# A change to a kernel

A Trainium2 kernel in Tile. Each change is traced through the code before it is run; then its result is given, and at the end why.

## The reference

~~~python
import jax, jax.numpy as jnp
from jax import lax
import numpy as np
D_MODEL = 1024
BATCH = 1
SEQ = 1024
DEPTH = 1
D_MIX = D_MODEL
D_POOL = D_MIX // 2
D_LRU = D_MIX - D_POOL
POOL_WINDOWS = (2, 4, 8, 16)
N_POOL_GROUPS = len(POOL_WINDOWS)
POOL_GROUP_WIDTH = D_POOL // N_POOL_GROUPS
LRU_HEADS = 8
LRU_BLOCK = D_LRU // LRU_HEADS
CONV_WIDTH = 4
LRU_C = 8.0
D_FF = 4 * D_MODEL
PLE_DIM = 256
RMS_EPS = 1e-6
D_IN_PROJ = D_POOL + D_LRU + D_LRU
kernel_name = "hybrid_pool_rglru_block"
def rms_norm(x, g):
    xf = x.astype(jnp.float32)
    y = xf * lax.rsqrt(jnp.mean(xf * xf, axis=-1, keepdims=True) + RMS_EPS)
    return (y * g.astype(jnp.float32)).astype(x.dtype)
def multiscale_pool_mixer(u, pool_w, pool_b, pool_scale):
    B, S, _ = u.shape
    ug = u.reshape(B, S, N_POOL_GROUPS, POOL_GROUP_WIDTH).astype(jnp.float32)
    csum = jnp.cumsum(ug, axis=1)
    t = jnp.arange(S)
    outs = []
    for g, w in enumerate(POOL_WINDOWS):
        c = csum[:, :, g]
        c_lag = jnp.pad(c, ((0, 0), (w, 0), (0, 0)))[:, :S]
        count = jnp.minimum(t + 1, w).astype(jnp.float32)
        outs.append((c - c_lag) / count[None, :, None] - ug[:, :, g])
    d = jnp.stack(outs, axis=2).astype(u.dtype)
    y = jnp.einsum('bsgc,gcd->bsgd', d, pool_w) + pool_b
    return y.reshape(B, S, D_POOL) * pool_scale
def causal_depthwise_conv(u, w, b):
    S = u.shape[1]
    upad = jnp.pad(u, ((0, 0), (CONV_WIDTH - 1, 0), (0, 0)))
    y = b
    for k in range(CONV_WIDTH):
        y = y + upad[:, k:k + S] * w[k]
    return y
def _linear_recurrence_combine(c1, c2):
    a1, b1 = c1
    a2, b2 = c2
    return a1 * a2, a2 * b1 + b2
def rg_lru(u, gate_a_w, gate_a_b, gate_x_w, gate_x_b, lru_L):
    B, S, W = u.shape
    uh = u.reshape(B, S, LRU_HEADS, LRU_BLOCK)
    r = jax.nn.sigmoid(jnp.einsum('bshi,hij->bshj', uh, gate_a_w) + gate_a_b).reshape(B, S, W)
    i = jax.nn.sigmoid(jnp.einsum('bshi,hij->bshj', uh, gate_x_w) + gate_x_b).reshape(B, S, W)
    log_a = LRU_C * r.astype(jnp.float32) * jax.nn.log_sigmoid(lru_L.astype(jnp.float32))
    a = jnp.exp(log_a)
    mult = jnp.sqrt(-jnp.expm1(2.0 * log_a))
    is_first = (jnp.arange(S) == 0)[None, :, None]
    mult = jnp.where(is_first, 1.0, mult)
    b = mult * (i * u).astype(jnp.float32)
    _, h = lax.associative_scan(_linear_recurrence_combine, (a, b), axis=1)
    return h.astype(u.dtype)
def setup_inputs(seed: int = 0) -> dict:
    key = jax.random.key(seed)
    ks = jax.random.split(key, 24)
    f32 = jnp.float32
    nrm = lambda k, shape, scale: jax.random.normal(k, shape, f32) * scale
    gain = lambda k, shape: 1.0 + 0.05 * jax.random.normal(k, shape, f32)
    L = DEPTH
    rad = jnp.sqrt(jax.random.uniform(ks[12], (L, D_LRU), f32, 0.9 ** 2, 0.999 ** 2))
    lru_L = jnp.log(rad) - jnp.log1p(-rad)
    return {
        "x": jax.random.normal(ks[0], (BATCH, SEQ, D_MODEL), f32),
        "p": jax.random.normal(ks[1], (DEPTH, BATCH, SEQ, PLE_DIM), f32),
        "norm_mix_g": gain(ks[2], (L, D_MODEL)),
        "w_in": nrm(ks[3], (L, D_MODEL, D_IN_PROJ), D_MODEL ** -0.5),
        "pool_w": nrm(ks[4], (L, N_POOL_GROUPS, POOL_GROUP_WIDTH, POOL_GROUP_WIDTH), POOL_GROUP_WIDTH ** -0.5),
        "pool_b": nrm(ks[5], (L, N_POOL_GROUPS, POOL_GROUP_WIDTH), 0.01),
        "pool_scale": gain(ks[6], (L, D_POOL)),
        "conv_w": nrm(ks[7], (L, CONV_WIDTH, D_LRU), CONV_WIDTH ** -0.5),
        "conv_b": nrm(ks[8], (L, D_LRU), 0.01),
        "gate_a_w": nrm(ks[9], (L, LRU_HEADS, LRU_BLOCK, LRU_BLOCK), LRU_BLOCK ** -0.5),
        "gate_a_b": nrm(ks[10], (L, LRU_HEADS, LRU_BLOCK), 0.01),
        "gate_x_w": nrm(ks[11], (L, LRU_HEADS, LRU_BLOCK, LRU_BLOCK), LRU_BLOCK ** -0.5),
        "gate_x_b": nrm(ks[13], (L, LRU_HEADS, LRU_BLOCK), 0.01),
        "lru_L": lru_L,
        "w_out": nrm(ks[14], (L, D_MIX, D_MODEL), D_MIX ** -0.5),
        "norm_mlp_g": gain(ks[15], (L, D_MODEL)),
        "w_up": nrm(ks[16], (L, D_MODEL, D_FF), D_MODEL ** -0.5),
        "w_down": nrm(ks[17], (L, D_FF, D_MODEL), D_FF ** -0.5),
        "norm_ple_g": gain(ks[18], (L, D_MODEL)),
        "w_ple_gate": nrm(ks[19], (L, D_MODEL, D_MODEL), D_MODEL ** -0.5),
        "b_ple_gate": nrm(ks[20], (L, D_MODEL), 0.01),
        "w_ple_proj": nrm(ks[21], (L, PLE_DIM, D_MODEL), PLE_DIM ** -0.5),
        "norm_final_g": gain(ks[22], (D_MODEL,)),
    }
def reference(x, p, norm_mix_g, w_in, pool_w, pool_b, pool_scale, conv_w, conv_b,
              gate_a_w, gate_a_b, gate_x_w, gate_x_b, lru_L, w_out, norm_mlp_g,
              w_up, w_down, norm_ple_g, w_ple_gate, b_ple_gate, w_ple_proj, norm_final_g):
    h = x
    for l in range(DEPTH):
        z = rms_norm(h, norm_mix_g[l])
        proj = z @ w_in[l]
        u_pool = proj[..., :D_POOL]
        u_lru = proj[..., D_POOL:D_POOL + D_LRU]
        u_gate = proj[..., D_POOL + D_LRU:]
        y_pool = multiscale_pool_mixer(u_pool, pool_w[l], pool_b[l], pool_scale[l])
        xb = causal_depthwise_conv(u_lru, conv_w[l], conv_b[l])
        y_lru = rg_lru(xb, gate_a_w[l], gate_a_b[l], gate_x_w[l], gate_x_b[l], lru_L[l])
        y_lru = y_lru * jax.nn.gelu(u_gate)
        h = h + jnp.concatenate([y_pool, y_lru], axis=-1) @ w_out[l]
        z = rms_norm(h, norm_mlp_g[l])
        h = h + jnp.square(jax.nn.relu(z @ w_up[l])) @ w_down[l]
        z = rms_norm(h, norm_ple_g[l])
        gate = jax.nn.sigmoid(z @ w_ple_gate[l] + b_ple_gate[l])
        h = h + gate * (p[l] @ w_ple_proj[l])
    return rms_norm(h, norm_final_g)
_drawn_inputs = setup_inputs
def setup_inputs(seed=0):
    import zlib
    import numpy as np
    out = dict(_drawn_inputs(seed))
    spreads = {}
    factors = {'pool_b': 8.0,
     'conv_b': 6.399,
     'gate_a_b': 64.0,
     'gate_x_b': 64.0,
     'norm_ple_g': 23.814,
     'b_ple_gate': 200.0}
    for name, (base, spread) in spreads.items():
        noise = np.random.default_rng([zlib.crc32(name.encode()), seed]).standard_normal(out[name].shape)
        drawn = base * np.exp(spread * noise) if base else spread * noise
        out[name] = __import__('jax').numpy.asarray(drawn.astype(out[name].dtype))
    for name, factor in factors.items():
        out[name] = (out[name] * factor).astype(out[name].dtype)
    return out
~~~

## The kernel

This version passes the check below. Parts that the changes do not touch are left out, as marked.

~~~python
from contextlib import ExitStack
import concourse.bass as bass
import concourse.tile as tile
from concourse import mybir
from concourse._compat import with_exitstack
F32 = mybir.dt.float32
F32R = mybir.dt.float32r
AF = mybir.ActivationFunctionType
ALU = mybir.AluOpType
P = 128
S = 1024
D = 1024
DFF = 4096
HALF = 512
EPS = 1e-6
WARM = 17
LATER = ((), (0, 1), (2, 3), (4, 5), (6, 7), (), ())
LAST_POOL = (3, 6)
GROUPS = (slice(0, 512), slice(512, 768), slice(768, 1024))
NT = D // P
ORDER = ((0, 1, 2, 3, 4, 5, 6, 7), (2, 3, 4, 5, 6, 7, 0, 1), (0, 1, 4, 5, 6, 7, 2, 3))
FETCH = ((0, 1, 2, 3), (0, 1), (2, 3))
NLRU = 4
# ... lines 24 to 32 stand in the diff
for _name, _w in (
    ("g_mix", 8), ("g_mlp", 8), ("g_ple", 8), ("g_fin", 8), ("pool_b", 4), ("pool_s", 4),
    ("conv_w", 16), ("conv_b", 4), ("ga_b", 4), ("gx_b", 4), ("lru_l", 4), ("b_ple", 8),
):
    COLS[_name] = _n
    _n += _w
NVEC = _n
@with_exitstack
def block_kernel(
    ctx: ExitStack,
    tc: tile.TileContext,
    xT: bass.AP,
    pT: bass.AP,
    vec: bass.AP,
    w_lru: bass.AP,
    w_in: bass.AP,
    pool_w: bass.AP,
    gates: bass.AP,
    w_out: bass.AP,
    w_up: bass.AP,
    w_down: bass.AP,
    w_gate: bass.AP,
    w_proj: bass.AP,
    outT: bass.AP,
):
    nc = tc.nc
    pool = ctx.enter_context(tc.tile_pool(name="pool", bufs=1))
    wp = ctx.enter_context(tc.tile_pool(name="wp", bufs=2))
    pp = ctx.enter_context(tc.tile_pool(name="pp", bufs=2, space=bass.MemoryType.PSUM))
    pd = ctx.enter_context(tc.tile_pool(name="pd", bufs=4, space=bass.MemoryType.PSUM))
    def fixed(name, dt):
        return pool.tile([P, S], dt, name=name)
    h_all = pool.tile([P, NT, S], F32, name="h")
# ... lines 66 to 80 stand in the diff
        if one or len(turn) % 2 == 1:
            return [(slice(0, S), banks(name))]
        return [(hs, bank(f"{name}_{hs.start}")) for hs in HALVES]
    def f32(ap):
        return ap.bitcast(F32)
    def col(name, i):
        c = COLS[name] + i
        return vecs[:, c : c + 1]
    def split(src, hi, lo, g=None, eng=None):
        if g is None:
            nc.scalar.activation(hi, src, AF.Copy)
            (eng or nc.vector).tensor_tensor(lo, src, f32(hi), ALU.subtract)
# ... lines 93 to 145 stand in the diff
    def small_weights(name, raw):
        hi, lo = HL[:, 2], HL[:, 3]
        split(raw, hi, lo)
        return hi, lo
    def mm(parts, whi, wlo, zhi, zlo, first, last):
        outs = [
            (slice(hs.start + n, hs.start + min(n + HALF, w)), ps[:, n : min(n + HALF, w)])
            for hs, ps in parts
            for w in (hs.stop - hs.start,)
            for n in range(0, w, HALF)
        ]
        for w, z in ((whi, zhi), (whi, zlo), (wlo, zhi)):
            for hs, ps in outs:
                nc.tensor.matmul(
                    ps, w, z[:, hs],
                    start=first and z is zhi and w is whi,
                    stop=last and w is wlo,
                )
    def kblk(t, k):
        return t[:, k * P : (k + 1) * P]
# ... lines 166 to 172 left out
    nc.scalar.activation(eps, ones_f[:, :1], AF.Copy, scale=EPS)
# ... lines 174 to 177 left out
    class Norm:
        def __init__(self, name, acc, tmp, eng=None):
            self.name, self.acc, self.tmp = name, acc, tmp
            self.eng = eng or nc.vector
            self.n = {}
        def add(self, t, hs=slice(0, S)):
            n = self.n.get(hs.start, 0)
            if n == 0:
                nc.scalar.activation(self.acc[:, hs], t[:, hs], AF.Square)
            else:
                sq = self.tmp[n % len(self.tmp)][:, hs]
                nc.scalar.activation(sq, t[:, hs], AF.Square)
                self.eng.tensor_tensor(self.acc[:, hs], self.acc[:, hs], sq, ALU.add)
            self.n[hs.start] = n + 1
        def sums(self, halves=HALVES):
            parts = []
            for hs in halves:
                n = hs.stop - hs.start
                j = (hs.start // HALF) % 2
                hi, lo = HL[:, 2 * j, :n], HL[:, 2 * j + 1, :n]
                o = bank(f"{self.name}_ps{hs.start}")[:, :n]
                nc.vector.tensor_copy(hi, self.acc[:, hs])
                nc.vector.tensor_tensor(lo, self.acc[:, hs], f32(hi), ALU.subtract)
                nc.tensor.matmul(o, ones, hi, start=True, stop=False)
                nc.tensor.matmul(o, ones, lo, start=False, stop=True)
                parts.append((hs, o))
            return parts
        def sums_of(self, hs, squares):
            o = bank(f"{self.name}_ps{hs.start}")[:, : hs.stop - hs.start]
            for n, sq in enumerate(squares):
                nc.tensor.matmul(o, ones_f, sq, start=n == 0, stop=n == len(squares) - 1)
            return [(hs, o)]
        def rstd(self, out, parts=None):
            for hs, o in parts or self.sums():
                nc.scalar.activation(out[:, hs], o, AF.Sqrt, bias=eps, scale=1.0 / D)
                nc.vector.reciprocal(out[:, hs], out[:, hs])
    norm = Norm("n0", T[0], T[1:3], nc.gpsimd)
    ps_l = [psum(f"ps_l{o}") for o in range(3)]
    for _ in range(WARM):
        nc.tensor.matmul(ps_l[2][0][1][:, :P], ones, ones, start=True, stop=True)
    for k in range(NT):
        for hs in HALVES if k == 0 else (slice(0, S),):
            nc.sync.dma_start(H[k][:, hs], xT[k * P : (k + 1) * P, hs])
            split(H[k][:, hs], A[k][0][:, hs], A[k][1][:, hs], col("g_mix", k))
            if hs.start == 0:
                if k == 0:
                    ask()
                elif k == 1:
                    ask()
                whi, wlo = weights() if k else asked.pop(0)
        norm.add(H[k])
        if k == NT - 1:
            norm.rstd(R)
        for o in range(3):
            mm(ps_l[o], kblk(whi, o), kblk(wlo, o), *A[k], k == 0, k == NT - 1)
    nc.gpsimd.memset(T[5], 0.0)
    rv = T[5].rearrange("p (n a t c) -> p n a t c", n=2, a=2, t=2)
    for pair in range(2):
        for a in range(2):
            for par in range(2):
                r = slice(64 * par, 64 * par + 64)
                nc.sync.dma_start(rv[r, pair, a, :, r], gates[pair, a, par])
# ... lines 240 to 242 left out
    neg, e, s, s2, poly, cpos, cneg = (sp[:, i] for i in range(7))
    nc.vector.tensor_scalar_mul(neg, lv, -1.0)
    nc.vector.tensor_tensor(e, lv, neg, ALU.max)
    nc.scalar.activation(e, e, AF.Exp, scale=-1.0)
    nc.vector.tensor_scalar_add(s, e, 2.0)
    nc.vector.reciprocal(s, s)
    nc.vector.tensor_tensor(s, s, e, ALU.mult)
# ... lines 250 to 258 left out
    def project(i):
        whi, wlo = weights()
        ps = psum(f"ps_i{i}")
        for k in range(NT):
            mm(ps, kblk(whi, k), kblk(wlo, k), *A[k], k == 0, k == NT - 1)
        return ps
    def normed(dst, parts):
        for hs, ps in parts:
            nc.vector.tensor_tensor(dst[:, hs], ps, R[:, hs], ALU.mult)
    def conv(o, ps):
        u, xb = (H[6], T[4])[o % 2], H[o]
        normed(u, ps)
        nc.scalar.activation(
            xb, u, AF.Identity, bias=col("conv_b", o), scale=col("conv_w", 4 * o + TAPS - 1)
        )
        for j in range(1, TAPS):
            nc.vector.scalar_tensor_tensor(
                xb[:, j:], u[:, : S - j], col("conv_w", 4 * o + TAPS - 1 - j), xb[:, j:],
                ALU.mult, ALU.add,
            )
        split(xb, *B[4 + o])
    LSETS = ((H[4], H[5], H[6]), (H[7], T[3], T[4]))
    gate_w, mix_w = {}, {}
    def ask_gates(pair):
        gate_w[pair] = small_weights(f"gw{pair}", T[5][:, pair * HALF : (pair + 1) * HALF])
    def ask_mix():
        raw = wp.tile([P, S], F32, tag="raw", name="pw_raw")[:, :HALF]
        nc.sync.dma_start(raw, pool_w)
        mix_w[0] = small_weights("pw", raw)
    def lru_gates(pair):
        hi, lo = gate_w[pair]
        for t in range(2):
            o = 2 * pair + t
            ct, rt, _ = LSETS[t]
            for a, (dst, b) in enumerate(((rt, "ga_b"), (ct, "gx_b"))):
                ps = psum(f"ps_g{a}{o}")
                mm(ps, kblk(hi, 2 * a + t), kblk(lo, 2 * a + t), *B[4 + o], True, True)
                for hs, part in ps:
                    nc.scalar.activation(dst[:, hs], part, AF.Sigmoid, bias=col(b, o))
            nc.gpsimd.tensor_tensor(H[o], H[o], ct, ALU.mult)
    def lru_scan(pair):
        for t in range(2):
            o = 2 * pair + t
            a, r, m = LSETS[t]
            nc.scalar.activation(a, r, AF.Exp, scale=cneg[:, o : o + 1])
            nc.scalar.activation(r, r, AF.Tanh, scale=cpos[:, o : o + 1])
            nc.scalar.activation(m, a, AF.Square)
            nc.vector.scalar_tensor_tensor(m, m, 1.0, r, ALU.add, ALU.mult)
        for t in range(2):
            o = 2 * pair + t
# ... lines 309 to 311 left out
            nc.vector.tensor_tensor(m, m, H[o], ALU.mult)
            nc.vector.tensor_tensor_scan(H[o], a, m, 0.0, ALU.mult, ALU.add)
    def gate_out(o, ps):
        g = (T[0], T[1], T[5])[o % 3]
        normed(g, ps)
        nc.scalar.activation(g, g, AF.Gelu_apprx_tanh)
        nc.vector.tensor_tensor(g, g, H[o], ALU.mult)
        split(g, *B[4 + o])
    def pool_windows(g, ps):
        w = WINDOWS[g]
        u, *st = T[:3]
        normed(u, ps)
        cur, step, n = u, 1, 0
        while step < w:
            nxt = st[n % 2]
            nc.gpsimd.tensor_tensor(nxt[:, step:], cur[:, step:], cur[:, : S - step], ALU.add)
            nc.vector.tensor_copy(nxt[:, :step], cur[:, :step])
            cur, step, n = nxt, 2 * step, n + 1
        nc.vector.tensor_tensor(cur[:, : w - 1], cur[:, : w - 1], recip_t[:, : w - 1], ALU.mult)
        nc.vector.tensor_tensor(cur[:, : w - 1], cur[:, : w - 1], u[:, : w - 1], ALU.subtract)
        nc.vector.scalar_tensor_tensor(
            cur[:, w - 1 :], cur[:, w - 1 :], 1.0 / w, u[:, w - 1 :], ALU.mult, ALU.subtract
        )
        split(cur, *B[g])
    def pool_mix(pair):
        whi, wlo = mix_w[0]
        for t in range(2):
            g = 2 * pair + t
            ps = psum(f"ps_p{g}")
            mm(ps, kblk(whi, g), kblk(wlo, g), *B[g], True, True)
            for hs, part in ps:
                nc.vector.tensor_scalar(
                    T[5][:, hs], part, col("pool_b", g), col("pool_s", g), ALU.add, ALU.mult
                )
            split(T[5], *B[g])
# ... lines 347 to 352 left out
    lru_gates(0)
    ask_gates(1)
    pool_windows(1, project(2))
    lru_scan(0)
    ps = project(3)
    lru_gates(1)
    ask_mix()
    pool_windows(2, ps)
    ps = project(4)
    pool_mix(0)
    pool_windows(3, ps)
    gate_out(0, project(5))
    lru_scan(1)
    gate_out(1, project(6))
# ... lines 367 to 373 stand in the diff
        ps = psum(f"ps_o{o}")
        for k in range(NT):
# ... lines 376 to 478 stand in the diff
            nc.sync.dma_start(rp, pT[k * P : (k + 1) * P, :])
            split(rp, *B[k])
# ... lines 481 to 486 stand in the diff
            ps = banks(f"ps_e{g}_{o}")
            pair = ps[:, :HALF], ps[:, HALF:]
        else:
            pair = bank(f"ps_e{g}_{o}"), bank(f"ps_j{g}_{o}")
        return [x[:, : hs.stop - hs.start] for x in pair]
    def ple_gate(g, hs, o, pg):
        if o in FETCH[g]:
# ... lines 494 to 500 stand in the diff
    def ple_out(hs, o, pg, pj, add=True, last=False):
        t = T[3 + o % 2][:, : hs.stop - hs.start]
        hv = H[o][:, hs]
        nc.vector.tensor_tensor(t, pg, R[:, hs], ALU.mult)
        nc.scalar.activation(t, t, AF.Sigmoid, bias=col("b_ple", o))
        if last:
            nc.scalar.activation(root, t[:, :1], AF.Sqrt)
        e = T[3 + (o + last) % 2][:, : hs.stop - hs.start]
        nc.vector.tensor_tensor(e, t, pj, ALU.mult)
        nc.vector.tensor_tensor(hv, hv, e, ALU.add)
        if add:
            fin.add(H[o], hs)
    out_v = outT.rearrange("(o p) s -> p o s", p=P)
    def store(os, hs):
        nc.sync.dma_start(out_v[:, os, hs], h_all[:, os, hs])
    def finish(hs):
        fin.rstd(rfin, fin.sums((hs,)))
        for o in range(NT):
            hv = H[o][:, hs]
            nc.vector.scalar_tensor_tensor(hv, hv, col("g_fin", o), rfin[:, hs], ALU.mult, ALU.mult)
            if o % 4 == 3:
                store(slice(o - 3, o + 1), hs)
    def finish_last(hs, tiles, end, squares):
        fin.rstd(rfin, fin.sums_of(hs, squares))
        for n, o in enumerate(tiles):
            hv = H[o][:, hs]
            eng = nc.gpsimd if n in LAST_POOL else nc.vector
            eng.tensor_tensor(hv, hv, rfin[:, hs], ALU.mult)
            if n % 2 == 1:
                store(slice(o - 1, o + 1), hs)
        hv = H[end][:, hs]
        nc.vector.scalar_tensor_tensor(hv, hv, col("g_fin", end), rfin[:, hs], ALU.mult, ALU.mult)
        store(slice(end - 1, end + 1), hs)
    for g, hs in enumerate(GROUPS):
        for n, o in enumerate(ORDER[g]):
            pg, pj = ple_psum(g, hs, o)
            if g == 0 and n < 2:
# ... lines 538 to 548 stand in the diff
                ple_proj(hs, o, pj)
                ple_gate(g, hs, o, pg)
            if g == 0 and 1 <= n < 5:
                raw = wp.tile([P, S], F32, tag="raw", name=f"wg0_{n + 3}_raw")
                nc.sync.dma_start(raw, w_gate[n + 3])
                split(raw, *B[n + 3], eng=nc.gpsimd)
                gate_p[n + 3] = B[n + 3]
            end = g == len(GROUPS) - 1
            if g > 0 or n > 1:
# ... lines 558 to 564 stand in the diff
                hv = H[o][:, hs]
                if n >= 6:
                    sq = T[1 + n % 2][:, hs]
                    nc.scalar.activation(sq, hv, AF.Square)
                    squares.append(sq)
                if n < NT - 1:
                    nc.scalar.activation(hv, hv, AF.Identity, scale=col("g_fin", o))
# ... lines 572 to 577 stand in the diff
    w_up, w_down, norm_ple_g, w_ple_gate, b_ple_gate, w_ple_proj, norm_final_g,
):
    import numpy as np
    import concourse.bacc as bacc
    from concourse.bass_utils import run_bass_kernel_spmd
    def c(a):
        return np.ascontiguousarray(a)
    def cols(a):
        return np.asarray(a).reshape(-1, P).T
    def tiles(w):
        w = np.asarray(w)
        return c(w.reshape(w.shape[0] // P, P, w.shape[1] // P, P).transpose(2, 1, 0, 3)).reshape(
            w.shape[1] // P, P, w.shape[0]
        )
    wi = np.asarray(w_in)[0]
    first = wi[:, 512 : 512 + 3 * P]
    rest = np.concatenate([wi[:, 512 + 3 * P : 1024], wi[:, :512], wi[:, 1024:]], axis=1)
    conv = np.asarray(conv_w)[0].reshape(TAPS, NLRU, P).transpose(2, 1, 0).reshape(P, NLRU * TAPS)
    vec = np.concatenate(
        [
            cols(norm_mix_g), cols(norm_mlp_g), cols(norm_ple_g), cols(norm_final_g), cols(pool_b),
            cols(pool_scale), conv, cols(conv_b), cols(gate_a_b), cols(gate_x_b), cols(lru_L),
            cols(b_ple_gate),
        ],
        axis=1,
# ... lines 603 to 609 stand in the diff
        "vec": c(vec),
        "w_lru": c(first),
        "w_in": tiles(rest),
# ... lines 613 to 620 stand in the diff
    nc = bacc.Bacc("TRN2", target_bir_lowering=False, num_devices=1, dynamic_dma_scratch_size=2048)
    args = [
        nc.dram_tensor(f"in_{n}", a.shape, mybir.dt.from_np(a.dtype), kind="ExternalInput").ap()
        for n, a in ins.items()
    ]
    args.append(nc.dram_tensor("outT", (D, S), F32, kind="ExternalOutput").ap())
    with tile.TileContext(nc) as tc:
        block_kernel(tc, *args)
    r = run_bass_kernel_spmd(nc, [{f"in_{n}": a for n, a in ins.items()}], core_ids=[0])
    return c(r.results[0]["outT"].T)[None]
~~~

## The check

Each version is built for the chip and then run in the instruction-level simulator with its race detector on. The run must end, and the outputs must be finite and agree with the reference within bounds. A version can fail by a data race, a semaphore race, a deadlock, NaN or inf, wrong values, a read of memory that it has not written, or a refusal by the build. The simulator fills memory that was never written with NaN and refuses most reads of bytes that still belong to an earlier tile. Tile gives a tile its slot at its first write; tiles of one tag take their slots in the order in which the code first writes them, while other ready work may be reordered; a deadlock over slots is found when the kernel is built.

## Change 1, to the kernel above

~~~diff
--- before.py
+++ after.py
@@ -24,9 +24,9 @@
 NPOOL = 4
 WINDOWS = (2, 4, 8, 16)
 TAPS = 4
-CHUNK = 4
-Q = 2 * P
+CHUNK = 8
 NCHUNK = DFF // P // CHUNK
+NPAIR = DFF // P // 2
 PLE = 256
 COLS = {}
 _n = 0
@@ -66,15 +66,28 @@
     H = [h_all[:, i] for i in range(NT)]
     T = [fixed(f"t{i}", F32) for i in range(6)]
     A = [(fixed(f"ah{i}", F32R), fixed(f"al{i}", F32R)) for i in range(NT)]
-    B = [(fixed(f"bh{i}", F32R), fixed(f"bl{i}", F32R)) for i in range(NT)]
+    spaces = {}
+    def space(name, n, dt):
+        spaces[name] = ExitStack()
+        sb = spaces[name].enter_context(tc.tile_pool(name=name, bufs=1))
+        return [sb.tile([P, S], dt, name=f"{name}{i}") for i in range(n)]
+    def leave(name):
+        spaces.pop(name).close()
+    def pairs(tiles):
+        return list(zip(tiles[::2], tiles[1::2]))
     R = fixed("rstd", F32)
     HL = pool.tile([P, 4, HALF], F32R, name="hl")
-    hl = HL.rearrange("p a b -> p (a b)")
+    dram = ctx.enter_context(tc.tile_pool(name="act", bufs=1, space=bass.MemoryType.DRAM))
+    ACT = [
+        [[dram.tile([P, S], F32, name=f"act{c}_{ij}_{tp}") for tp in range(2)] for ij in range(4)]
+        for c in range(NCHUNK)
+    ]
+    B = pairs(space("y", 12, F32R)) + pairs(space("y2", 4, F32R))
     def bank(name):
         return pd.tile([P, HALF], F32, tag="pd", name=name)
     def banks(name):
         return pp.tile([P, S], F32, tag="pp", name=name)
-    HALVES = (slice(0, HALF), slice(HALF, S))
+    HALVES = FIRST, SECOND = slice(0, HALF), slice(HALF, S)
     turn = []
     def psum(name, one=False):
         turn.append(name)
@@ -93,53 +106,118 @@
         else:
             nc.scalar.activation(hi, src, AF.Identity, scale=g)
             nc.vector.scalar_tensor_tensor(lo, src, g, f32(hi), ALU.mult, ALU.subtract)
+    def raw_tile(name):
+        return wp.tile([P, S], F32, tag="raw", name=f"{name}_raw")
+    def weight_tiles(name):
+        return [wp.tile([P, S], F32R, tag=f"w{x}", name=f"{name}_{x}") for x in ("hi", "lo")]
     def load_weights(src, name, width=S, eng=None):
-        raw = wp.tile([P, S], F32, tag="raw", name=f"{name}_raw")[:, :width]
-        hi = wp.tile([P, S], F32R, tag="whi", name=f"{name}_hi")[:, :width]
-        lo = wp.tile([P, S], F32R, tag="wlo", name=f"{name}_lo")[:, :width]
+        raw = raw_tile(name)[:, :width]
+        hi, lo = (t[:, :width] for t in weight_tiles(name))
         nc.sync.dma_start(raw, src)
         split(raw, hi, lo, eng=eng)
         return hi, lo
-    SUMS = (
-        (T[4], B[7][0], B[7][1]),
-        (T[5], hl[:, :S], hl[:, S:]),
-    )
-    pairs = []
-    def load_pair(src, name):
-        raw = wp.tile([P, S], F32, tag="raw", name=f"{name}_raw")
-        hi = wp.tile([P, S], F32R, tag="whi", name=f"{name}_hi")
-        lo = wp.tile([P, S], F32R, tag="wlo", name=f"{name}_lo")
-        nc.sync.dma_start(raw, src)
-        sums, shi, slo = SUMS[len(pairs) % 2]
-        pairs.append(name)
-        a11, a12, a21, a22 = (raw[:, i * Q : (i + 1) * Q] for i in range(4))
-        s1, s2, s4 = (sums[:, i * Q : (i + 1) * Q] for i in range(3))
-        nc.gpsimd.tensor_tensor(s1, a21, a22, ALU.add)
-        nc.gpsimd.tensor_tensor(s2, s1, a11, ALU.subtract)
-        nc.gpsimd.tensor_tensor(s4, a12, s2, ALU.subtract)
-        nc.gpsimd.tensor_tensor(a21, a11, a21, ALU.subtract)
-        split(raw, hi, lo)
-        split(sums[:, : 3 * Q], shi[:, : 3 * Q], slo[:, : 3 * Q])
-        def at(t, i):
-            return t[:, i * Q : (i + 1) * Q]
-        main = {n: (at(hi, i), at(lo, i)) for i, n in enumerate(("A11", "A12", "S3", "A22"))}
-        return main | {n: (at(shi, i), at(slo, i)) for i, n in enumerate(("S1", "S2", "S4"))}
-    todo = [(w_lru[k * P : (k + 1) * P, :], f"wl{k}", 3 * P, None) for k in range(NT)]
-    todo += [(w_in[i], f"wi{i}", S, nc.gpsimd if i < 3 else None) for i in range(9)]
-    todo += [(w_out[o], f"wo{o}", S, None) for o in range(NT)]
-    todo += [(w_up[f], f"wu{f}", S, None) for f in range(CHUNK)]
-    for c in range(NCHUNK):
-        fs = [f for f in range((c + 1) * CHUNK, (c + 2) * CHUNK) if f < DFF // P]
-        ups = [(w_up[f], f"wu{f}", S, None) for f in fs]
-        todo += ups[:2] + [(w_down[c, q], f"wd{c}_{q}") for q in range(NT // 2)] + ups[2:]
+    def split_weights(name, *srcs):
+        hi, lo = weight_tiles(name)
+        n = 0
+        for src in srcs:
+            w = src.shape[-1]
+            split(src, hi[:, n : n + w], lo[:, n : n + w])
+            n += w
+        return [(hi[:, hs], lo[:, hs]) for hs in HALVES]
+    def gp(op, to, x, y):
+        nc.gpsimd.tensor_tensor(to, x, y, op)
+    up_raw, up_spare = {}, []
+    def load_up(m):
+        if m >= NPAIR:
+            return
+        up_raw[m] = [raw_tile(f"wu{m}_{i}") for i in range(2)] if m % 2 == 0 else up_spare[:2]
+        for i, hs in enumerate((slice(0, S), slice(S, 2 * S))):
+            nc.sync.dma_start(up_raw[m][i], w_up[m][:, hs])
+    def up_blocks(m):
+        a, b = up_raw[m]
+        return a, b, a[:, FIRST], a[:, SECOND], b[:, FIRST], b[:, SECOND]
+    def up_step(m, step):
+        name = f"wu{m}_{step}"
+        if m == 0:
+            if step == 0:
+                load_up(0)
+            a, b, a11, a12, a21, a22 = up_blocks(0)
+            s1, s2 = (R[:, hs] for hs in HALVES)
+            if step == 0:
+                gp(ALU.add, s1, a21, a22)
+                gp(ALU.subtract, s2, s1, a11)
+                gp(ALU.subtract, a21, a11, a21)
+                return split_weights(name, s2, a21)
+            if step == 1:
+                w = split_weights(name, a22, s1)
+                load_up(1)
+                return w
+            if step == 2:
+                w = split_weights(name, a)
+                gp(ALU.subtract, a12, a12, s2)
+                return w
+            return split_weights(name, a12)
+        a, b, a11, a12, a21, a22 = up_blocks(m)
+        s1 = T[5][:, HALVES[m % 2]]
+        if step == 0:
+            w = split_weights(name, a)
+            gp(ALU.add, s1, a21, a22)
+            gp(ALU.subtract, a21, a11, a21)
+            return w
+        if step == 1:
+            gp(ALU.subtract, a11, s1, a11)
+            gp(ALU.subtract, a12, a12, a11)
+            w = split_weights(name, a)
+            load_up(m + 1)
+            return w
+        return split_weights(name, b if step == 2 else s1)
+    W, X = {}, {}
+    TYPES = ("P1", "P2", "P6", "P7", "P4", "P5", "P3")
+    def load_w(c, ij):
+        if c < NCHUNK:
+            for qp in range(2):
+                load_w_part(c, ij, qp)
+    def load_w_part(c, ij, qp):
+        if c < NCHUNK:
+            nc.sync.dma_start(W[ij, qp], w_down[c, ij, qp])
+    def load_x_part(c, ij, tp):
+        if c < NCHUNK:
+            nc.sync.dma_start(X[ij, tp], ACT[c][ij][tp])
+    def down_step(c, kind, qp):
+        name = f"wd{c}_{kind}_{qp}"
+        w11, w12, w21, w22 = (W[ij, qp] for ij in range(4))
+        s1 = T[4 + qp]
+        if kind == "P1":
+            return split_weights(name, w11)
+        if kind == "P2":
+            w = split_weights(name, w12)
+            gp(ALU.add, s1, w21, w22)
+            gp(ALU.subtract, w21, w11, w21)
+            gp(ALU.subtract, w11, s1, w11)
+            gp(ALU.subtract, w12, w12, w11)
+            return w
+        src, ij = {"P6": (w11, 0), "P7": (w21, 2), "P4": (w22, 3), "P5": (s1, None), "P3": (w12, 1)}[kind]
+        w = split_weights(name, src)
+        if ij is not None:
+            load_w_part(c + 1, ij, qp)
+        return w
+    todo = [(load_weights, w_lru[k * P : (k + 1) * P, :], f"wl{k}", 3 * P) for k in range(NT)]
+    todo += [(load_weights, w_in[i], f"wi{i}", S, nc.gpsimd if i < 3 else None) for i in range(9)]
+    todo += [(load_weights, w_out[o], f"wo{o}") for o in range(NT)]
+    todo += [(up_step, m, step) for m in range(NPAIR) for step in range(4)]
+    todo += [
+        (down_step, c, kind, qp) for c in range(NCHUNK) for kind in TYPES for qp in range(2)
+    ]
     for g, os in enumerate(FETCH):
-        todo += [(w_gate[o], f"wg{g}_{o}", S, nc.gpsimd if g else None) for o in os]
+        todo += [
+            (load_weights, w_gate[o], f"wg{g}_{o}", S, nc.gpsimd if g else None) for o in os
+        ]
     todo.reverse()
     asked = []
     def ask():
         if todo:
-            args = todo.pop()
-            asked.append(load_weights(*args) if len(args) == 4 else load_pair(*args))
+            fn, *args = todo.pop()
+            asked.append(fn(*args))
     def weights():
         ask()
         return asked.pop(0)
@@ -367,7 +445,7 @@
     pool_mix(1)
     gate_out(2, project(7))
     gate_out(3, project(8))
-    norm = Norm("n1", T[0], T[1:3])
+    norm = Norm("n1", T[4], T[5:])
     for o in range(NT):
         whi, wlo = weights()
         nc.sync.dma_start(H[o], xT[o * P : (o + 1) * P, :])
@@ -376,103 +454,210 @@
             mm(ps, kblk(whi, k), kblk(wlo, k), *B[k], k == 0, k == NT - 1)
         for hs, part in ps:
             nc.vector.tensor_tensor(H[o][:, hs], H[o][:, hs], part, ALU.add)
-        split(H[o], *A[o], col("g_mlp", o))
         norm.add(H[o])
-    pend = []
-    FIRST, SECOND = HALVES
-    def up(f):
-        whi, wlo = weights()
-        ps = psum(f"ps_u{f}", f >= CHUNK)
-        for k in range(NT):
-            mm(ps, kblk(whi, k), kblk(wlo, k), *A[k], k == 0, k == NT - 1)
-        pend.append((f, ps))
-        if f == 0:
-            return
-        if f == 1:
-            norm.rstd(R)
-        for f, ps in pend:
-            t = T[f % 2]
-            for hs, part in ps:
-                nc.vector.scalar_tensor_tensor(t[:, hs], part, 0.0, R[:, hs], ALU.max, ALU.mult)
-            nc.scalar.activation(t, t, AF.Square)
-        pend.clear()
-        if f % 2 == 1:
-            b11, b12 = (T[0][:, hs] for hs in HALVES)
-            b21, b22 = (T[1][:, hs] for hs in HALVES)
-            t1, t2 = (T[2][:, hs] for hs in HALVES)
-            t4 = T[3][:, HALVES[f % CHUNK // 2]]
-            nc.vector.tensor_tensor(t1, b12, b11, ALU.subtract)
-            nc.vector.tensor_tensor(t2, b22, t1, ALU.subtract)
-            nc.vector.tensor_tensor(b12, b22, b12, ALU.subtract)
-            nc.vector.tensor_tensor(t4, b21, t2, ALU.subtract)
-    def split_acts(t):
-        for i in range(3):
-            split(T[i], *B[3 * t + i])
-        hs = HALVES[t]
-        split(T[3][:, hs], B[6][0][:, hs], B[6][1][:, hs])
-    ACTS = {"B11": (0, 0), "T3": (0, 1), "B21": (1, 0), "B22": (1, 1), "T1": (2, 0), "T2": (2, 1)}
-    def product(name, w, a):
-        ps = bank(name)
-        whi, wlo = w
-        for t in range(2):
-            if a == "T4":
-                (zhi, zlo), hs = B[6], HALVES[t]
+        z = T[o % 2]
+        nc.scalar.activation(z, H[o], AF.Identity, scale=col("g_mlp", o))
+        if o % 2 == 1:
+            z11, z12, z21, z22 = (T[i][:, hs] for i in range(2) for hs in HALVES)
+            t2, t3, t4, t1 = (T[i][:, hs] for i in (2, 3) for hs in HALVES)
+            for to, x, y in ((t1, z12, z11), (t2, z22, t1), (t3, z22, z12), (t4, z21, t2)):
+                nc.vector.tensor_tensor(to, x, y, ALU.subtract)
+            split(T[2], *A[o // 2])
+            split(T[3], *A[4 + o // 2])
+    def half(pair, i):
+        return pair[0][:, HALVES[i]], pair[1][:, HALVES[i]]
+    def up_operand(kind, t):
+        if kind in ("P6", "P7"):
+            return half(A[t], int(kind == "P7"))
+        if kind in ("P4", "P5"):
+            return half(A[4 + t], int(kind == "P5"))
+        if kind in ("P1", "P2"):
+            return half(B[t], int(kind == "P2"))
+        return half(B[4 + t // 2], t % 2)
+    def mlp_bank(name):
+        turn.append(name)
+        return banks(name)[:, :HALF] if len(turn) % 3 == 0 else bank(name)
+    def product(ps, w, operand, ts=range(4)):
+        (whi, wlo) = w
+        for t in ts:
+            zhi, zlo = operand(t)
+            mm([(FIRST, ps)], kblk(whi, t), kblk(wlo, t), zhi, zlo, t == 0, t == 3)
+    def add(to, x, y=None, eng=None):
+        (eng or nc.vector).tensor_tensor(to, to if y is None else y, x, ALU.add)
+    def up_sums(m):
+        c1, c2 = T[2 * (m % 2)], T[2 * (m % 2) + 1]
+        c11, c12, c21, c22 = (c[:, hs] for c in (c1, c2) for hs in HALVES)
+        return c1, c2, c11, c12, c21, c22, T[4 if m else 5][:, HALVES[m % 2]]
+    def finish_up(m, c1, c2):
+        c, t = divmod(m, 4)
+        for i, x in enumerate((c1, c2)):
+            nc.vector.scalar_tensor_tensor(x, x, 0.0, R, ALU.max, ALU.mult)
+            nc.scalar.activation(x, x, AF.Square)
+            for j, hs in enumerate(HALVES):
+                nc.sync.dma_start(ACT[c][2 * i + j][t // 2][:, HALVES[t % 2]], x[:, hs])
+    def copy(to, x):
+        nc.scalar.activation(to, x, AF.Copy)
+    leave("y2")
+    up_spare += space("wu", 4, F32)
+    for o in range(0, NT, 2):
+        t = o // 2
+        for i in range(2):
+            split(H[o + i][:, FIRST], *half(B[t], i), col("g_mlp", o + i))
+    for o in range(1, NT, 2):
+        t = o // 2
+        split(H[o][:, SECOND], *half(B[4 + t // 2], t % 2), col("g_mlp", o))
+    def up_first():
+        c1, c2, c11, c12, c21, c22, s = up_sums(0)
+        ps = {}
+        ws = {}
+        for kinds in (("P6", "P7"), ("P4", "P5")):
+            for kind, w in zip(kinds, weights()):
+                ws[kind] = w
+                ps[kind] = mlp_bank(f"ps_{kind}_u0")
+                product(ps[kind], w, lambda t, kind=kind: up_operand(kind, t), range(3))
+        for kind in ("P6", "P7", "P4", "P5"):
+            product(ps[kind], ws[kind], lambda t, kind=kind: up_operand(kind, t), range(3, 4))
+        copy(s, ps["P6"])
+        add(c22, ps["P7"], s)
+        add(c21, ps["P4"], c22)
+        add(c22, ps["P5"])
+        add(c12, ps["P5"], s)
+        norm.rstd(R)
+        ws["P1"], ws["P2"] = weights()
+        ws["P3"], _ = weights()
+        for kind in ("P1", "P2", "P3"):
+            x = ps[kind] = mlp_bank(f"ps_{kind}_u0")
+            product(x, ws[kind], lambda t, kind=kind: up_operand(kind, t))
+            if kind == "P1":
+                copy(c11, x)
+                for to in (c12, c21, c22):
+                    add(to, x)
             else:
-                i, h = ACTS[a]
-                (zhi, zlo), hs = B[3 * t + i], HALVES[h]
-            mm([(hs, ps)], kblk(whi, t), kblk(wlo, t), zhi, zlo, t == 0, t == 1)
-        return ps
-    def down(c, after=None):
-        u = T[3][:, SECOND]
+                add(c11 if kind == "P2" else c12, x)
+        finish_up(0, c1, c2)
+    def up_pair(m):
+        c1, c2, c11, c12, c21, c22, s = up_sums(m)
+        def of(kind, w):
+            ps = mlp_bank(f"ps_{kind}_u{m}")
+            product(ps, w, lambda t: up_operand(kind, t))
+            return ps
+        wa, wb = weights()
+        copy(s, of("P1", wa))
+        add(c11, of("P2", wb), s)
+        wa, wb = weights()
+        copy(c12, of("P3", wb))
+        add(s, of("P6", wa))
+        wa, wb = weights()
+        if m == NPAIR - 1:
+            open_down()
+        add(c22, of("P7", wa), s)
+        if m == NPAIR - 1:
+            prepare(0)
+            prepare(1)
+        add(c21, of("P4", wb), c22)
+        wa, _ = weights()
+        p5 = of("P5", wa)
+        add(c22, p5)
+        add(c12, p5)
+        add(c12, s, eng=nc.gpsimd)
+        finish_up(m, c1, c2)
+    NOPS = NCHUNK * len(TYPES)
+    def ring(n):
+        i = n % 3 if n < NOPS - len(TYPES) else n % 2
+        return A[2 * i : 2 * i + 2]
+    ring_of = [(n % 3 if n < NOPS - len(TYPES) else (n - NOPS + len(TYPES)) % 2) for n in range(NOPS)]
+    ready = [0]
+    def open_down():
+        leave("wu")
+        leave("y")
+        tiles = space("wd", 16, F32)
+        for i in range(4):
+            for j in range(2):
+                W[i, j] = tiles[2 * i + j]
+                X[i, j] = tiles[8 + 2 * i + j]
+        for j in range(2):
+            load_x_part(0, 0, j)
+            load_w_part(0, 0, j)
+        for i, l in ((2, 1), (1, 2), (3, 3)):
+            for j in range(2):
+                load_x_part(0, i, j)
+                load_w_part(0, l, j)
+    def prepare(n):
+        assert n == ready[0]
+        ready[0] += 1
+        c, kind = n // len(TYPES), TYPES[n % len(TYPES)]
+        for tp in range(2):
+            x11, x12, x21, x22 = (X[ij, tp] for ij in range(4))
+            t1 = T[2 + tp]
+            src, ij = {
+                "P1": (x11, None), "P2": (x21, None), "P6": (x11, 0), "P7": (x12, 1),
+                "P4": (x21, 2), "P5": (t1, None), "P3": (x22, 3),
+            }[kind]
+            split(src, *A[2 * ring_of[n] + tp])
+            if kind == "P2":
+                gp(ALU.subtract, t1, x12, x11)
+                gp(ALU.subtract, x11, x22, t1)
+                gp(ALU.subtract, x12, x22, x12)
+                gp(ALU.subtract, x21, x21, x11)
+            if ij is not None:
+                load_x_part(c + 1, ij, tp)
+    def prepare_ahead(n):
+        while ready[0] < NOPS and ready[0] <= n + 2 and ring_of[ready[0]] not in ring_of[n : ready[0]]:
+            prepare(ready[0])
+    def z3(k, hs):
+        pair = A[4 + k // 2] if hs.start < HALF else A[k // 2]
+        n = (k % 2) * HALF + hs.start % HALF
+        return [x[:, n : n + hs.stop - hs.start] for x in pair]
+    def ple_in(o, hs, norm):
+        split(H[o][:, hs], *z3(o, hs), col("g_ple", o))
+        norm.add(H[o], hs)
+    def down(n):
+        c, kind = divmod(n, len(TYPES))
+        kind = TYPES[kind]
+        last = c == NCHUNK - 1
+        def operand(t):
+            return half(A[2 * ring_of[n] + t // 2], t % 2)
         for q in range(NT // 2):
-            w = weights()
+            if q % 2 == 0:
+                ws = weights()
+            if q == int(not last):
+                prepare_ahead(n)
+            if q == 2 and n == NOPS - 1:
+                open_ple()
             d1, d2 = 2 * q, 2 * q + 1
             c11, c12, c21, c22 = (H[d][:, hs] for d in (d1, d2) for hs in HALVES)
-            def of(n, a, b):
-                return product(f"ps_{n}_{c}_{q}", w[a], b)
-            def add(to, x, eng=nc.vector):
-                eng.tensor_tensor(to, to, x, ALU.add)
-            p1 = of("p1", "A11", "B11")
-            add(c11, p1)
-            nc.scalar.activation(u, p1, AF.Copy)
-            add(c11, of("p2", "A12", "B21"))
-            if after is not None:
-                after(d1)
-            p7 = of("p7", "S3", "T3")
-            add(c21, p7)
-            add(c22, p7)
-            add(c21, of("p4", "A22", "T4"))
-            add(u, of("p6", "S2", "T2"))
-            add(c21, u, nc.gpsimd)
-            if after is not None:
-                after(d2)
-            p5 = of("p5", "S1", "T1")
-            add(c12, p5)
-            add(c22, p5)
-            add(c12, of("p3", "S4", "B22"))
-            add(c22, u, nc.gpsimd)
-            add(c12, u, nc.gpsimd)
-    norm2 = Norm("n2", T[0], T[1:3], nc.gpsimd)
-    def ple_in(o, hs=FIRST):
-        split(H[o][:, hs], A[o][0][:, hs], A[o][1][:, hs], col("g_ple", o))
-        norm2.add(H[o], hs)
-    for f in range(CHUNK):
-        up(f)
-        if f % 2 == 1:
-            split_acts(f // 2)
-    for c in range(NCHUNK - 1):
-        up((c + 1) * CHUNK)
-        up((c + 1) * CHUNK + 1)
-        down(c)
-        split_acts(0)
-        up((c + 1) * CHUNK + 2)
-        up((c + 1) * CHUNK + 3)
-        split_acts(1)
-    down(NCHUNK - 1, ple_in)
-    fin = Norm("n3", T[0], T[1:3])
-    rfin = T[5]
-    gate_p, held, squares = {}, [], [T[0][:, GROUPS[-1]]]
-    root = pool.tile([P, 1], F32, name="root")
+            u = T[q // 2][:, HALVES[q % 2]]
+            x = mlp_bank(f"ps_{kind}_d{c}_{q}")
+            product(x, ws[q % 2], operand)
+            if kind == "P1":
+                copy(u, x)
+                add(c11, x)
+            elif kind == "P2":
+                add(c11, x)
+                if last:
+                    ple_in(d1, FIRST, norm2)
+            elif kind == "P6":
+                add(u, x)
+                add(c12, u, eng=nc.gpsimd)
+            elif kind == "P7":
+                add(u, x)
+                add(c21, u, eng=nc.gpsimd)
+                add(c22, u, eng=nc.gpsimd)
+            elif kind == "P4":
+                add(c21, x)
+                if last:
+                    ple_in(d2, FIRST, norm2)
+            elif kind == "P5":
+                add(c12, x)
+                add(c22, x)
+            else:
+                add(c12, x)
+        if last and kind == "P5":
+            norm2.rstd(R, norm2.sums((FIRST,)))
+    def open_ple():
+        leave("wd")
+        B[:] = pairs(space("ple", 16, F32R))
+        ple_operands()
     ple = []
     def ple_operands():
         for k, (rp, rw) in enumerate(((T[4], T[5]), (T[3], T[4]))):
@@ -481,6 +666,17 @@
             nc.sync.dma_start(rw, w_proj[k * P : (k + 1) * P, :])
             split(rw, *B[2 + k])
             ple.append((*B[k], *B[2 + k]))
+    up_first()
+    for m in range(1, NPAIR):
+        up_pair(m)
+    norm2 = Norm("n2", X[0, 0], [X[0, 1]])
+    for n in range(NOPS):
+        down(n)
+    norm2 = Norm("n2b", T[0], T[1:3])
+    fin = Norm("n3", T[0], T[1:3])
+    rfin = T[5]
+    gate_p, held, squares = {}, [], [T[0][:, GROUPS[-1]]]
+    root = pool.tile([P, 1], F32, name="root")
     def ple_psum(g, hs, o):
         turn.append(o)
         if len(turn) % 2 == 1:
@@ -494,7 +690,8 @@
             gate_p[o] = weights()
         whi, wlo = gate_p[o]
         for k in range(NT):
-            mm([(hs, pg)], kblk(whi, k), kblk(wlo, k), *A[k], k == 0, k == NT - 1)
+            zhi, zlo = z3(k, hs)
+            mm([(slice(0, hs.stop - hs.start), pg)], kblk(whi, k), kblk(wlo, k), zhi, zlo, k == 0, k == NT - 1)
     def ple_proj(hs, o, pj):
         for k, (hi, lo, wh, wl) in enumerate(ple):
             mm([(hs, pj)], kblk(wh, o), kblk(wl, o), hi, lo, k == 0, k == len(ple) - 1)
@@ -538,11 +735,9 @@
                 ple_gate(g, hs, o, pg)
                 held.append((o, pg, pj))
                 if n == 0:
-                    ple_operands()
                     continue
                 for o, pg, pj in held:
                     ple_proj(hs, o, pj)
-                norm2.rstd(R, norm2.sums((hs,)))
                 for o, pg, pj in held:
                     ple_out(hs, o, pg, pj)
             else:
@@ -558,7 +753,7 @@
                 ple_out(hs, o, pg, pj, not end or n < 6, end and n == NT - 1)
             if g == 0 and n > 0:
                 for o in LATER[n - 1]:
-                    ple_in(o, SECOND)
+                    ple_in(o, SECOND, norm2)
                 if n == NT - 2:
                     norm2.rstd(R, norm2.sums((SECOND,)))
             if end:
@@ -572,6 +767,7 @@
             if g > 0 and n == 2:
                 finish(GROUPS[g - 1])
     finish_last(GROUPS[-1], ORDER[-1][:-1], ORDER[-1][-1], squares)
+    leave("ple")
 def kernel(
     x, p, norm_mix_g, w_in, pool_w, pool_b, pool_scale, conv_w, conv_b,
     gate_a_w, gate_a_b, gate_x_w, gate_x_b, lru_L, w_out, norm_mlp_g,
@@ -603,7 +799,9 @@
     )
     gates = np.stack([np.asarray(g)[0].reshape(2, 2, 2, 64, 64) for g in (gate_a_w, gate_x_w)])
     gates = gates.transpose(1, 0, 3, 4, 2, 5)
-    wd = np.asarray(w_down)[0].reshape(NCHUNK, CHUNK // 2, 2, P, NT // 2, 2, P)
+    wu = np.asarray(w_up)[0].reshape(NT // 2, 2, P, NPAIR, 2, P).transpose(3, 2, 4, 1, 0, 5)
+    wd = np.asarray(w_down)[0].reshape(NCHUNK, CHUNK // 2, 2, P, 2, 2, 2, P)
+    wd = wd.transpose(0, 6, 2, 4, 3, 5, 1, 7)
     ins = {
         "xT": c(np.asarray(x)[0].T),
         "pT": c(np.asarray(p)[0, 0].T),
@@ -613,8 +811,8 @@
         "pool_w": c(np.asarray(pool_w)[0].transpose(1, 0, 2)).reshape(P, NPOOL * P),
         "gates": c(gates),
         "w_out": tiles(np.asarray(w_out)[0]),
-        "w_up": tiles(np.asarray(w_up)[0]),
-        "w_down": c(wd.transpose(0, 4, 3, 5, 2, 1, 6)).reshape(NCHUNK, NT // 2, P, 2 * CHUNK * P),
+        "w_up": c(wu).reshape(NPAIR, P, 2 * D),
+        "w_down": c(wd).reshape(NCHUNK, 4, 2, P, S),
         "w_gate": tiles(np.asarray(w_ple_gate)[0]),
         "w_proj": c(np.asarray(w_ple_proj)[0]),
     }
~~~

### Trace

1. The hunks, in order.
 - Constants: CHUNK 8, NCHUNK 4, NPAIR 16, Q removed.
 - B moves from `pool` into the re-openable pools "y" (12 tiles) and "y2" (4 tiles). DRAM tiles ACT are added.
 - Weight loading: `load_up`, `up_step`, `down_step`, `split_weights`, tags raw/whi/wlo, buffers R, T4, T5, W.
 - w_out loop: norm in T4/T5, z in T0/T1, T-sums in T2/T3, split into A.
 - MLP: `up_first`, `up_pair`, `finish_up`, `open_down`, `prepare`, `down`, on T0 to T5, A rings, X/W tiles, `mlp_bank`.
 - PLE: `z3` operands, "ple" pool, norm2 in X tiles and then T0.
 - Host layouts of w_up and w_down.

2. Space. B was 16 tiles of 4 KiB = 64 KiB. Now y+y2 = 48+16, y+wu = 48+16, wd = 16×4 = 64, ple = 64 KiB. No phase exceeds the old B, and `root` existed before. The total does not grow. Pools close last-in first-out: y2, then wu, then y, wd and ple.

3. Weight queue count. up_first calls `weights()` four times and each up_pair four times: 64 for 16×4 steps. down calls it at q=0 and q=2: 28×2 = 56, matching 4×7×2. Each call asks one ahead, and whi/wlo have two buffers. Step (0,0) is asked at o=7 of w_out and takes both raw slots, which wo6 and wo7 release by their splits. Step (0,1) runs `load_up(1)` into `up_spare`, filled just before `up_first()`. `load_up(2)` comes at (1,1), after (0,3) has read the last of pair 0. No slot cycle appears here.

4. R as scratch. Is s2 in R destroyed by `norm.rstd(R)` before it is read? Step (0,2), asked by the second `weights()`, does `gp(ALU.subtract, a12, a12, s2)` before rstd in the code. Step (0,3) reads only a12, so the order holds.

5. Layout and algebra. w_up becomes [m,p,j,i,t,c], so `a` holds a11|a12 for output j=0, and `b` holds a21|a22. In the w_out loop t1=z12-z11, t2=z22-t1, t3=z22-z12, t4=z21-t2. A[t] is t2|t3 and A[4+t] is t4|t1, matching `up_operand`. The sums are c11=P1+P2, c21=P1+P6+P7+P4, c22=P1+P6+P7+P5 and c12=P1+P6+P5+P3, which is correct for this sign of t4. For m≥1 the steps return (A11,A12), (S2,S4), (S3,A22), (S1), consumed in that order. Weights are right.

6. PSUM. up_first holds P6, P7, P4 and P5 together. `mlp_bank` sends every third to pp, so at most three use pd's four slots. The sums release them before norm's two banks. Operands are float32r tiles 512 wide, with one bank per output. Legal.

7. First pair, T buffers. For m=0, c1,c2 = T0,T1 and s = T5 FIRST. The norm accumulator T4 is untouched until rstd. Step (1,0) writes T5 SECOND. m=1 uses T2,T3 with s in T4 SECOND, after rstd in code order. A middle pair, m=8, uses T0,T1, T4 FIRST and T5 FIRST. These are disjoint from their neighbours.

8. Last pair, m=15. `open_down()` runs after the third `weights()`. The up_spare readers (`b`, step 2) are already issued and step 3 reads only T5. P1, P2 and P3, which use B, are issued as well. ACT[0] was written by pairs 0 to 3. prepare(0) and prepare(1) write A0..A3 after P6 and P7 were issued, while P4 and P5 read A4..A7. Those buffers hold up.

9. What else does prepare(1) write? TYPES[1] is "P2", so for tp=0,1 it executes `gp(ALU.subtract, t1, x12, x11)` with `t1 = T[2 + tp]`, hence all 1024 columns of T2 and T3. In up_pair(15), `c1, c2 = T[2 * (m % 2)], T[2 * (m % 2) + 1]`, and 15 % 2 = 1 gives T2 and T3. At that moment c11 = P1+P2, c12 = P3 and c22 = s+P7 sit there, not yet finished or stored.

10. Does anything save them? The call is between `add(c22, of("P7", wa), s)` and `add(c21, of("P4", wb), c22)`; `finish_up(m, c1, c2)` comes only at the end. No copy is taken. Tile tracks overlaps on T2/T3 and keeps the code's order: the partial sums are replaced by X12-X11 of chunk 0, then P4, P5 and s are added to that. finish_up squares these values and stores them into ACT[3]. This is an ordered overwrite, finite and with no race.

11. The damage goes both ways. T1 for chunk 0 must survive in T2/T3 until the preparation of "P5" (n=5), which reads `(t1, None)`. The remaining adds and finish_up(15) overwrite it with the squared activations of pair 15. X11, X12 and X21 are probably computed from the right t1, since those gp operations precede the adds in order, but P5's operand is garbage. P5 goes into c12 and c22 of every output tile, so the second half of the sequence gets a wrong product over one quarter of the MLP. Pair 15 also makes 256 of 4096 features wrong everywhere.

12. Remaining places. The w_down layout [c,j,i,qp,p,qh,t,col] fits W[ij,qp] and `ws[q % 2]`. Rings: n<21 cycle over 3, the last seven over 2, and `prepare_ahead` refuses a ring still in use. In the last chunk A4..A7 are free for z3 FIRST, since ring 2 was last used at n=20. norm2 starts writing X[0,0] at n=22 q=0, after prepare(23), the last reader of x11, was issued in the same q. At n=27 `open_ple` closes wd after down_step(3,P3,1) was asked at q=0. z3 SECOND uses A0..A3, written in the PLE phase after the products. No earlier stop is visible.

13. Weighing. The T2/T3 collision is certain on every schedule, because dependency tracking enforces the harmful order. It would not stop the build or trip the race detector, and the bytes are all written, so NaN is not expected. The errors are a large part of the MLP output, far above rounding, and the final norm does not hide them. The forecast is wrong values.

Verdict before the run: it gives wrong values (chance of passing: 3 in 100).

### Result

The version gave wrong values.

~~~text
output 0 (1, 1024, 1024): relative error 7.901e-01 (under 2e-2 is asked for); farthest at (0, 685, 75): -2.265310764312744 for 2.718259572982788
~~~

## Trying a fix

Steps 9 to 11 name the fault: the early `prepare(1)` and pair 15 overwrite each other in T2 and T3. The finite relative error of 7.901e-01 fits both damages, and (0, 685, 75) lies in the half that P5's bad operand reaches.

~~~diff
--- before.py
+++ after.py
@@ -554,5 +554,4 @@
         if m == NPAIR - 1:
             prepare(0)
-            prepare(1)
         add(c21, of("P4", wb), c22)
         wa, _ = weights()
~~~

`prepare(0)` writes only A0 and A1. `down(0)` at q=1 calls `prepare_ahead(0)`, which now prepares 1 and 2, on rings 1 and 2, after pair 15 is stored and before `down(1)`. T2 and T3 then hold t1 undisturbed until P5, since u uses T0 and T1 and the weights use T4 and T5. No space is added. The recounted products agree; a fault hidden in left-out lines or the PLE phase remains the risk. Chance of passing: 88 in 100.

The patched version passed the check.

The patched version passed in the simulator and was not run on a chip. The patch cures the fault: `prepare(1)` now comes from `prepare_ahead(0)` in `down(0)`, after `finish_up` of pair 15, and t1 then lives untouched until P5. It gives up the early preparation of n = 1 inside the last up pair. Calling `prepare(1)` right after that `finish_up` would be another place.

## Why change 1 failed

Tile orders accesses to overlapping bytes as the code writes them, and cannot know that an overwritten value was still wanted. A fixed buffer may therefore take a new value only after the last read of the old one in code order. Before the change up products were finished out of PSUM through T0 and T1, and T2 and T3 never held an unfinished up product.

Tile keeps the code's order of these writes, so a chip would compute the same wrong values (not run).

The trace in hindsight. The forecast was right. Steps 9 and 10 decided it: `t1 = T[2 + tp]` meets c1 and c2 because 15 % 2 = 1, and `finish_up` comes later. Step 11 adds the reverse damage to t1; moving the preparation of n = 1 behind `finish_up` serves both directions. One detail of step 11 is off: the new X12 is `x22` minus `x12` and does not read t1. Recounted: 64 up steps, 56 `weights()` calls over the 28 calls of `down`, ring 2 last used at n = 20, prepare(23) issued at n = 22 with q = 0, and 256 of 4096 features. The result settles that no build refusal, race or NaN was met before the wrong values. The pass of the patched version settles, for the simulator, the doubts on layout, weight queue and rings.

To carry over. When preparation for a later phase is pulled into a loop trip that is not yet finished, list every scratch buffer it writes and compare it with the buffers which that trip still holds, in both directions, up to each value's last read.
